# A change to a kernel

A Trainium2 kernel in raw Bass. Each change is traced through the code before it is run; then its result is given, and at the end why.

## The inputs

From the reference program:

~~~python
D_MODEL = 1024
BATCH = 1
SEQ = 256
DEPTH = 4
N_MIXERS = 3
GRID_W = 64
D_FF = 2816
NORM_EPS = 1e-6
HG_HEADS = 8
HG_DK = D_MODEL // HG_HEADS
HG_DV = D_MODEL // HG_HEADS
HG_CHUNK = 16
NA_HEADS = 16
NA_HEAD_DIM = D_MODEL // NA_HEADS
NA_WIN_R = 8
NA_WIN_C = 16
MLA_HEADS = 16
MLA_Q_LORA = 768
MLA_KV_LORA = 256
MLA_NOPE = 64
MLA_ROPE = 32
MLA_V = 64
ROPE_THETA = 10000.0
Q_BLOCK = 128
N_A = (DEPTH + 2) // 3
N_B = (DEPTH + 1) // 3
N_C = DEPTH // 3
NEG_INF = -1e30
DEPTH_2 = 2
HEAD_DIM = 64
CONV_CH = 256
CONV_K = 31
SC_CH = 256
SC_K = 3
SWA_Q_HEADS = 4
SWA_KV_HEADS = 2
WINDOW = 128
BLOCK = 128
FOX_HEADS = 4
N_BUCKETS = 32
MAX_DISTANCE = 128
N_BRANCH = 4
EPS = 1e-6
NEG_INF_2 = -1e30
SWA_COLS = (SWA_Q_HEADS + 2 * SWA_KV_HEADS) * HEAD_DIM
FOX_COLS = 3 * FOX_HEADS * HEAD_DIM + FOX_HEADS
SPLITS = tuple(int(s) for s in np.cumsum(_SIZES)[:-1])
IN_COLS = int(sum(_SIZES))
_drawn_inputs = setup_inputs
def setup_inputs(seed=0):
    out = dict(first_inputs(seed))
    for name, value in second_inputs(seed + 1).items():
        if name != "x":
            out[name + "_2"] = value
    return out
def setup_inputs(seed=0):
    import zlib
    import numpy as np
    out = dict(_drawn_inputs(seed))
    spreads = {}
    factors = {'na_q_norm': 8.0,
     'na_k_norm': 8.0,
     'mla_q_a_norm': 8.0,
     'mla_kv_a_norm': 8.0,
     'mla_q_norm': 8.0,
     'mla_k_norm': 8.0,
     'conf_dw_b_2': 4.549,
     'conf_ln_g_2': 45.752,
     'conf_ln_b_2': 113.125,
     'swa_q_norm_2': 50.442,
     'swa_k_norm_2': 56.626,
     'swa_sink_2': 200.0,
     'fox_q_norm_2': 54.164,
     'fox_k_norm_2': 58.955,
     'ffn2_norm_2': 12.257,
     'rel_bias_2': 49.096,
     'ffn1_norm_2': 8.0,
     'b_forget_2': 28.056,
     'mix_norm_2': 2.68}
    for name, (base, spread) in spreads.items():
        noise = np.random.default_rng([zlib.crc32(name.encode()), seed]).standard_normal(out[name].shape)
        drawn = base * np.exp(spread * noise) if base else spread * noise
        out[name] = __import__('jax').numpy.asarray(drawn.astype(out[name].dtype))
    for name, factor in factors.items():
        out[name] = (out[name] * factor).astype(out[name].dtype)
    return out
~~~

## The kernel

This version passes the check below. Parts that the changes do not touch are left out, as marked.

~~~python
from contextlib import ExitStack
import numpy as np
import concourse.bass as bass
from concourse import mybir
F32 = mybir.dt.float32
F32R = mybir.dt.float32r
BF16 = mybir.dt.bfloat16
U8 = mybir.dt.uint8
ACT = mybir.ActivationFunctionType
ALU = mybir.AluOpType
AX_X = mybir.AxisListType.X
P = 128
T = 256
TT = T // P
D = 1024
KC = D // P
# ... lines 17 to 23 left out
SPARE = 2
TILES = 16
SLAB = TILES * P
NEG = -1e30
HG_HEADS = 8
HG_LAYERS = (0, 3)
HALVES = (1, 2, 4, 8, 16, 32, 64)
GROUP = HG_HEADS // 2
# ... lines 32 to 37 left out
NA_DIM = 64
GRID_W = 64
# ... lines 40 to 43 left out
MLA_KV = 256
NOPE = 64
# ... lines 46 to 51 stand in the diff
MAX_DISTANCE = 128
LAYERS_1 = 4
# ... lines 54 to 58 left out
    at, out = 0, []
    for kind in MIXERS:
# ... lines 61 to 63 left out
        at = ffn2 + FFN_SLABS
        out.append((ffn1, mix, ffn2))
    return out, at
STAGES, SLABS = plan()
def gate_sigmoids():
    done, out = 0, []
    for kind in MIXERS:
# ... lines 71 to 77 left out
PARAMS = {}
def _params():
    at = 0
# ... lines 81 to 93 left out
CONSTS = {}
# ... lines 95 to 102 stand in the diff
    return at
# ... lines 104 to 110 stand in the diff
        return self[sem]
    def now(self, sem):
        return self.get(sem, 0)
def build(nc, W, PRM, CST, START, RPB, XIN, OUT, TOE_ROWS, TOE):
    ctx = ExitStack()
    with ctx:
        def sb(name, shape, dt=F32):
            return ctx.enter_context(nc.sbuf_tensor(name, shape, dt))
        def sem(name):
            return ctx.enter_context(nc.semaphore(name))
        raw = sb("raw", [P, RAW, SLAB])
        high = sb("high", [P, HIGH, SLAB], F32R)
        low = sb("low", [P, LOW, SLAB], F32R)
# ... lines 124 to 129 stand in the diff
        gs = sb("gs", [P, 2, T])
        sg = sb("sg", [P, 2, T])
        ends = sb("ends", [P, 2 * KC, T], F32R)
# ... lines 133 to 135 left out
        rstd = sb("rstd", [P, T])
        rstdT = sb("rstdT", [P, TT])
        var = sb("var", [P, 2, T])
        guess = sb("guess", [P, 2, T])
        newt = sb("newt", [P, 2 * T])
# ... lines 141 to 143 left out
        oml = sb("oml", [P, 2, HG_HEADS])
        noml = sb("noml", [P, 2, HG_HEADS])
        lbt = sb("lbt", [P, 6 * HG_HEADS])
# ... lines 147 to 152 stand in the diff
        gates, ups = wide[:, 0:2], wide[:, 2:4]
# ... lines 154 to 171 left out
        toe_loaded = sem("toe_loaded")
# ... lines 173 to 178 stand in the diff
        lb_max = sem("lb_max")
# ... lines 180 to 183 left out
        evac = sem("evac")
# ... lines 185 to 188 left out
        root_ready = sem("root_ready")
# ... lines 190 to 193 left out
        guess_ready = sem("guess_ready")
        rstd_ready = sem("rstd_ready")
        norm_ready = sem("norm_ready")
# ... lines 197 to 218 left out
        log_ready = sem("log_ready")
        rot_done = sem("rot_done")
        stored = sem("stored")
        def par(name, i=0, n=1, p=P):
            a, _ = PARAMS[name]
            return prm[0:p, a + i:a + i + n]
        def con(name, i=0, n=None, p=P):
            a, w = CONSTS[name]
            return cst[0:p, a + i:a + i + (w if n is None else n)]
        ident = con("ident")
        ones = con("ones")
        def region(at, n=1):
            return work[:, at * KC * T:(at + n) * KC * T]
# ... lines 232 to 259 left out
        hg_o, hg_sq = act3(0), act3(3)
# ... lines 261 to 265 left out
        squares_at = {"na": [bits(8, 2), bits(8, 3)], "branches": [bits(3, 0), bits(3, 1)]}
# ... lines 267 to 272 left out
        ml_krr, ml_sqr, ml_krot = act3(4)[:, 0, :], act3(4)[:, 1:5, :], act3(4)[:, 5, :]
        ml_rkv, ml_rq = act3(4)[:, 6, :], act3(4)[:, 7, :]
        ml_sqk, ml_qg = act3(0)[:, 0, :], act3(1)[:, 0:4, :]
        ml_v = region(6).rearrange("p (a n) -> p a n", a=TT)
        ml_sqn = act3(7)
        br_q, br_k = act3(0)[:, 0:4, :], act3(0)[:, 4:8, :]
        br_v = region(1)[:, 0:TT * 3 * P].rearrange("p (a n) -> p a n", a=TT)
        br_conv = region(1)[:, 768:1280].rearrange("p (a t) -> p a t", a=2)
        br_sq = region(1)[:, 1280:1792].rearrange("p (a t) -> p a t", a=2)
        UPAD, SPAD = CONV_K - 1, SC_K - 1
# ... lines 283 to 289 stand in the diff
        buffers["branches"] = [bits(9, j) for j in range(4)], [bits(3, 1), br_sq]
        br_sc = bits(3, 0)
# ... lines 292 to 298 stand in the diff
            half = SLAB // 2
# ... lines 300 to 307 left out
            def neighbourhood_bias(n):
# ... lines 309 to 312 left out
                sp.dma_start(na_b[rr * GRID_W:(rr + 1) * GRID_W, :, tt, key_row, :], src).then_inc(bias_loaded, 16)
            sp.dma_start(prm[:, :], PRM).then_inc(params_loaded, 16)
            sp.dma_start(x[:, :, :], XIN).then_inc(x_loaded, 16)
            sp.dma_start(raw[:, 0, 0:half], W[0][:, 0:half]).then_inc(first_half, 16)
            sp.dma_start(raw[:, 0, half:SLAB], W[0][:, half:SLAB]).then_inc(slab_loaded[0], 16)
            sp.dma_start(raw[:, 1, :], W[1]).then_inc(slab_loaded[1], 16)
            sp.dma_start(cst[:, :], CST).then_inc(consts_loaded, 16)
# ... lines 320 to 343 left out
        def _(pe):
# ... lines 345 to 431 left out
            def project_tokens(s, n_slabs, cols, k_per_slab):
                out = [bank() for _ in range(TT)]
                k = 0
                for j in range(n_slabs):
                    slab_in(s + j)
                    ks = list(range(k, min(k + k_per_slab, KC)))
                    for i, kk in enumerate(ks):
                        for tt in range(TT):
                            tok = slice(tt * P, (tt + 1) * P)
# ... lines 441 to 552 left out
            def hg(s):
# ... lines 554 to 579 left out
                def level(n, g):
                    half = HALVES[n]
# ... lines 582 to 612 left out
                def output_sums(g):
                    b = stat_bank()
                    for j in range(2):
# ... lines 616 to 622 stand in the diff
                def out_product(s, part, u):
                    if u == 0:
                        slab_in(s)
                    chunks(bank(), s, lambda k: mixed(GROUP * part + k), k_chunks=GROUP, first=8 * u).then_inc(slab_done if u else mid_done, 1)
# ... lines 627 to 637 left out
                def output_spread(q):
                    pe.wait_ge(root_ready, c.up(root_ready))
# ... lines 640 to 645 stand in the diff
                    project(s + 6 + n)
# ... lines 647 to 671 left out
                pe.wait_ge(mix_ready, c.up(mix_ready, GROUP))
# ... lines 673 to 688 left out
            def head_sums(kind, j, b):
# ... lines 690 to 704 stand in the diff
                for j in range(4):
                    spread(q, [(2 * j + i, acc[j][:, i, :]) for i in range(2)])
            def na(s):
# ... lines 708 to 727 left out
                pe.wait_ge(norm_ready, normed + 4)
# ... lines 729 to 734 left out
                pe.wait_ge(norm_ready, c.up(norm_ready, 8))
# ... lines 736 to 740 left out
                pe.wait_ge(ot_ready, ot_base + NA_HEADS // 2)
# ... lines 742 to 750 stand in the diff
                c.up(mix_ready, 9 + 2)
                c.up(norm_ready, 1 + 4 + 2 + 2)
                def up(s):
                    project(s, mixed, k_chunks=6)
                def keys_and_values(s):
                    slab_in(s)
                    for u in range(2):
                        chunks(bank(), s, lambda k: mixed(6 + k), k_chunks=2, first=8 * u).then_inc(mid_done, 1)
                        b = bank()
                        for tt in range(TT):
                            tok = slice(tt * P, (tt + 1) * P)
# ... lines 762 to 768 left out
                        last = nc.tensor.matmul(b[:, i, :], con("rot"), src, start=True, stop=True)
                    last.then_inc(rot_done, 1)
                def key_sums():
                    q, b = n_stat[0] % 2, stat_bank()
# ... lines 773 to 791 stand in the diff
                project(s + 2)
                pe.wait_ge(sq_ready, c.up(sq_ready))
                stats([(ones, ml_sq[:, 6 + i, :]) for i in range(2)])
# ... lines 795 to 798 left out
                pe.wait_ge(norm_ready, norms + 1)
# ... lines 800 to 813 left out
                pe.wait_ge(root_ready, c.up(root_ready))
# ... lines 815 to 818 left out
                for g in range(2):
                    pe.wait_ge(norm_ready, norms + 1 + g + 1)
# ... lines 821 to 828 left out
                ropes = bank()
# ... lines 830 to 955 left out
            def br_scores(h, tt):
                tok = slice(tt * P, (tt + 1) * P)
# ... lines 958 to 966 stand in the diff
                return br_v[:, kt, P + (h - SWA_HEADS) * 64:P + (h - SWA_HEADS) * 64 + 64]
            pe.wait_ge(zeros_ready, 1)
            ot_base = 0
            for layer, kind in enumerate(MIXERS):
                s1, sm, s2 = STAGES[layer]
# ... lines 972 to 976 left out
        def _(act):
# ... lines 978 to 984 left out
            def root(width, rows=P):
                tables("natural_log_exp_and_others")
                q = n_stat[0] % 2
                n_stat[0] += 1
                act.wait_ge(var_ready, c.up(var_ready))
                nc.scalar.activation(guess[0:rows, q, 0:width], var[0:rows, q, 0:width], ACT.Ln).then_inc(act_step, 1)
                act.wait_ge(act_step, c.up(act_step))
                nc.scalar.activation(guess[0:rows, q, 0:width], guess[0:rows, q, 0:width], ACT.Exp, scale=-0.5).then_inc(guess_ready, 1)
# ... lines 993 to 1080 left out
            def hg(s, which, gain):
# ... lines 1082 to 1094 left out
                def keys(n, g):
                    act.wait_ge(tree_ready, b_grown + GROWN[n - 1, g])
                    part = slice(g * GROUP, (g + 1) * GROUP)
# ... lines 1098 to 1147 left out
                for n in range(3, 7):
# ... lines 1149 to 1154 left out
                        output_highs(0)
# ... lines 1156 to 1168 stand in the diff
                c.up(tree_ready, len(GROWN))
# ... lines 1170 to 1176 left out
            def na(s, gain):
# ... lines 1178 to 1180 left out
                for j in range(8):
# ... lines 1182 to 1192 stand in the diff
                step = attention(NA_HEADS, "na", -1.0)
# ... lines 1194 to 1199 left out
            def mla(s, gain):
                def latents(*ks):
                    act.wait_ge(evac, c.up(evac))
                    square(ml_sq[:, ks[0]:ks[0] + 2, :], ml_c[:, ks[0]:ks[0] + 2, :])
                    for k in ks:
                        name, at = ("mla_kva", k - 6) if k >= 6 else ("mla_qa", k)
                        nc.scalar.activation(oh[:, k, :], ml_c[:, k, :], ACT.Identity, scale=par(name, at)).then_inc(ot_high, 1)
# ... lines 1207 to 1223 left out
                for j in range(2):
# ... lines 1225 to 1229 left out
                    if j == 0:
# ... lines 1231 to 1237 stand in the diff
                evacuated_square(ml_sqn[:, 2:4, :], ml_qn[:, 2:4, :])
# ... lines 1239 to 1245 stand in the diff
                evacuated_square(ml_sqn[:, 6:8, :], ml_qn[:, 6:8, :])
                ahead(s + 12)
# ... lines 1248 to 1254 stand in the diff
            def branches(s, gain, l):
# ... lines 1256 to 1259 left out
                for j in range(4):
                    src = (br_q[:, 0:2, :], br_k[:, 0:2, :], br_q[:, 2:4, :], br_k[:, 2:4, :])[j]
                    ahead(s + j)
# ... lines 1263 to 1274 stand in the diff
                sigmoid(sg[:, :, :], gs[:, :, :])
# ... lines 1276 to 1363 left out
            half = SLAB // 2
# ... lines 1365 to 1372 left out
            for layer, kind in enumerate(MIXERS):
                s1, sm, s2 = STAGES[layer]
# ... lines 1375 to 1387 left out
        def _(dve):
# ... lines 1389 to 1392 left out
            def link(ins):
                ins.then_inc(vec_step, 1)
                dve.wait_ge(vec_step, c.up(vec_step))
            def own(ins, signal):
                ins.then_inc(signal, 1)
                dve.wait_ge(signal, c.up(signal))
            def product(s=None):
                n = n_prod[0]
                n_prod[0] += 1
                if s is None:
                    dve.wait_ge(mid_done, c.up(mid_done))
                else:
                    dve.wait_ge(slab_done, s + 1)
                return prod[n % 2]
            def low_of(s, i=None):
                dve.wait_ge(high_ready, s + 1 if i is None else i * TURN + (s + 1))
                v.tensor_tensor(low[:, s % LOW, :], raw[:, s % RAW, :], high[:, s % HIGH, :].bitcast(F32),
                                ALU.subtract).then_inc(low_ready, 1)
# ... lines 1411 to 1415 left out
            def half_low(s, part, signal):
                if s >= LOW:
                    dve.wait_ge(slab_done, s + 1 - LOW)
                cols = slice(part * SLAB // 2, (part + 1) * SLAB // 2)
                v.tensor_tensor(low[:, s % LOW, cols], raw[:, s % RAW, cols], high[:, s % HIGH, cols].bitcast(F32),
                                ALU.subtract).then_inc(signal, 1)
            def variance(width, n, factor=1.0, rows=P):
                q = n_stat[0] % 2
                n_stat[0] += 1
                dve.wait_ge(stat_done, c.up(stat_done))
                v.tensor_scalar(var[0:rows, q, 0:width], stat[q][0:rows, :, :].rearrange("p a t -> p (a t)")[:, 0:width],
                                factor / n, factor * EPS, ALU.mult, ALU.add).then_inc(var_ready, 1)
                c.up(var_ready)
                return q
            def inverse_root(q, width, out=None, signal=None, rows=P):
                dve.wait_ge(guess_ready, c.up(guess_ready))
                y, w, t = guess[0:rows, q, 0:width], var[0:rows, q, 0:width], newt[0:rows, 0:width]
                out = y if out is None else out
                link(v.scalar_tensor_tensor(t, y, -0.5, y, ALU.mult, ALU.mult))
# ... lines 1435 to 1440 stand in the diff
                                       ALU.mult, ALU.subtract).then_inc(xg_ready, 1)
            def split(src, at, n, signal, out=None):
# ... lines 1443 to 1445 left out
            def low_part(chunk, gain):
                dve.wait_ge(xh_ready, c.up(xh_ready))
                v.scalar_tensor_tensor(xl[:, chunk, :], x[:, chunk, :], par(gain, chunk), xh[:, chunk, :].bitcast(F32),
                                       ALU.mult, ALU.subtract).then_inc(xg_ready, 1)
            def token_norm(s, low_early=False):
# ... lines 1451 to 1456 left out
                v.tensor_tensor(sqsum, x_squares[:, 0, :], x_squares[:, 1, :], ALU.add).then_inc(sum_ready, 1)
# ... lines 1458 to 1497 left out
            def ffn(s0, gain, low_early, between=None):
# ... lines 1499 to 1555 left out
                for j in range(4):
# ... lines 1557 to 1561 left out
                    ins = v.scalar_tensor_tensor(pair, acc[j][:, :, :], 0.5, pair, ALU.mult, ALU.add)
# ... lines 1563 to 1572 left out
            def attention(heads, kind, bias=None):
                probs, _ = buffers[kind]
                pairs = heads // 2
                def largest(h):
# ... lines 1577 to 1581 left out
                    for tt in range(TT):
                        added = bias(h, tt)
                        rows = b[:, tt, :].rearrange("p (r k) -> p r k", k=added.shape[-1])
# ... lines 1585 to 1610 left out
            def hg(s, which, gain):
# ... lines 1612 to 1633 left out
                def grow(n, g):
                    half = HALVES[n]
# ... lines 1636 to 1647 left out
                def taken(n, g):
                    half = HALVES[n]
                    nb = half_size // (2 * half)
                    pairs = pairs_of[g]
                    if half < HALVES[-1]:
# ... lines 1653 to 1659 left out
                        last.then_inc(vec_step, 1)
                        c.up(vec_step)
                        total[g] = new
                    if n == 0:
                        dve.wait_ge(copied, b_copied + COPIES["own", g])
# ... lines 1665 to 1676 left out
                def gated_outputs(g):
                    n = TREE_STEP["out", g]
                    dve.wait_ge(vec_step, c.now(vec_step))
                    for i in range(2):
                        b = 2 * g + i
                        dve.wait_ge(sq_ready, c.up(sq_ready))
                        last = v.scalar_tensor_tensor(hg_o[:, 2 * b:2 * b + 2, :], acc[2 * (n % 2) + i][:, :, :],
# ... lines 1684 to 1690 stand in the diff
                        dve.wait_ge(spread_done, c.up(spread_done))
# ... lines 1692 to 1694 left out
                def remainders(g):
                    for pair in (slice(2 * b, 2 * b + 2) for b in (2 * g, 2 * g + 1)):
                        dve.wait_ge(ot_high, c.up(ot_high))
                        v.tensor_tensor(ol[:, pair, :], hg_o[:, pair, :], oh[:, pair, :].bitcast(F32), ALU.subtract).then_inc(mix_ready, 2)
# ... lines 1699 to 1740 left out
                grow(3, 1)
# ... lines 1742 to 1748 stand in the diff
                output_root(q)
# ... lines 1750 to 1762 left out
                lows(s + 19)
# ... lines 1764 to 1770 stand in the diff
                remainders(1)
# ... lines 1772 to 1776 left out
            def na(s, gain):
                token_norm(s)
                def pair(out, m):
                    return out[:, 2 * m:2 * m + 2, :]
# ... lines 1781 to 1798 stand in the diff
                dve.wait_ge(bias_masked, NA_HEADS)
# ... lines 1800 to 1809 left out
            def mla(s, gain):
                def evacuated(out, bank, row):
                    own(v.tensor_tensor(out, bank[:, :, :], over(row, 2), ALU.mult), evac)
                def latent_lows(*ks):
                    for k in ks:
                        name, at = ("mla_kva", k - 6) if k >= 6 else ("mla_qa", k)
                        dve.wait_ge(ot_high, c.up(ot_high))
                        v.scalar_tensor_tensor(ol[:, k, :], ml_c[:, k, :], par(name, at), oh[:, k, :].bitcast(F32),
                                               ALU.mult, ALU.subtract).then_inc(mix_ready, 1)
# ... lines 1819 to 1828 left out
                    own(v.tensor_tensor(gs[:, 0:n, :], b[:, 0:n, :], over(con("sin"), n), ALU.mult), evac)
                    link(v.tensor_tensor(sg[:, 0:n, :], src, over(con("cos"), n), ALU.mult))
                    link(v.tensor_tensor(dst, gs[:, 0:n, :], sg[:, 0:n, :], ALU.add))
                def normed(out, gain, bank, signal=norm_ready):
                    dve.wait_ge(spread_done, c.up(spread_done))
                    if gain is None:
                        ins = v.tensor_tensor(out, out, bank[:, :, :], ALU.mult)
                    else:
                        ins = v.scalar_tensor_tensor(out, out, par(gain), bank[:, :, :], ALU.mult, ALU.mult)
# ... lines 1838 to 1841 left out
                def gained(m):
                    v.tensor_scalar(pair(ml_qg, m), pair(ml_qr, m), par("mla_qr"), None, ALU.mult).then_inc(mix_ready, 1)
# ... lines 1844 to 1864 left out
                for j in range(2):
# ... lines 1866 to 1869 left out
                    if j == 0:
                        rotation(ml_kr[:, 0:1, :], act3(4)[:, 5:6, :], 1)
                        inverse_root(latent_root, T, ml_rq)
                    lows(s + 5 + j)
# ... lines 1874 to 1882 stand in the diff
                for m in range(4):
                    normed(pair(ml_kn, m), "mla_kn", acc[m])
                evacuated(pair(ml_qn, 1), product(s + 9), ml_rq)
                lows(s + 9)
                for g in range(2):
# ... lines 1888 to 1897 stand in the diff
                dve.wait_ge(sq_ready, c.up(sq_ready, 3))
# ... lines 1899 to 1903 left out
                    normed(pair(ml_qn, m), "mla_qn", acc[2 + m])
# ... lines 1905 to 1915 stand in the diff
                    n_prod[0] += 1
                    normed(*((pair(ml_qr, 1), None, b) if j == 0 else (pair(ml_qn, 1 + j), "mla_qn", b)), signal=evac)
# ... lines 1918 to 1920 left out
            def branches(s, l, gain):
                token_norm(s)
                pads = (br_u[:, :, 0:UPAD], br_t[:, :, 0:SPAD])
                for pad in pads:
                    v.memset(pad, 0.0).then_inc(vec_step, 1)
                    c.up(vec_step)
                pairs = [(br_q[:, 0:2, :], f"swq{l}"), (br_k[:, 0:2, :], f"swk{l}"), (br_q[:, 2:4, :], f"fxq{l}"), (br_k[:, 2:4, :], f"fxk{l}")]
                for j in range(5):
# ... lines 1929 to 1952 stand in the diff
                        st, mx, b = small[:, h % 4, :], small[:, 4 + h % 4, 0:2], acc[2 * (i % 2) + h % 2][:, :, :]
# ... lines 1954 to 1958 left out
                                last = v.tensor_tensor_reduce(b[:, tt, :], b[:, tt, :], con("fxmask", tt * T, T), -1.0, -NEG, ALU.add, ALU.min, st[:, tt:tt + 1])
                        if h < SWA_HEADS:
                            link(last)
                            v.tensor_scalar(st[:, 0:2], mx, par(f"sink{l}", h), -1.0, ALU.max, ALU.mult).then_inc(logits_ready, 1)
# ... lines 1963 to 2125 left out
            dve.wait_ge(high_ready, 1)
            half_low(0, 1, low_ready)
# ... lines 2128 to 2134 stand in the diff
                link(v.tensor_tensor(rest, rest, lbt[:, 3 * n:4 * n], ALU.add))
                link(v.tensor_tensor(whole, rest, lbt[:, 0:n], ALU.add))
                link(v.reciprocal(whole, whole))
# ... lines 2138 to 2141 left out
            for layer, kind in enumerate(MIXERS):
                s1, sm, s2 = STAGES[layer]
# ... lines 2144 to 2157 left out
        def _(pool):
# ... lines 2159 to 2165 left out
            for tt in range(TT):
                for h in range(SWA_HEADS):
                    nc.gpsimd.tensor_tensor(toe[:, tt, h, :], toe[:, tt, h, :], start_const[:, SWMASK + tt * T:SWMASK + (tt + 1) * T],
                                            ALU.add).then_inc(toe_masked, 1)
# ... lines 2170 to 2176 left out
                nc.gpsimd.tensor_tensor(b, b, over(con("namask"), 4 * TT), ALU.add).then_inc(bias_masked, 1)
            steps = 0
            gates(SIG_HG[1])
            for l in range(LAYERS_2):
# ... lines 2181 to 2185 left out
                for k in range(1, CONV_K):
# ... lines 2187 to 2189 left out
                    ins = nc.gpsimd.tensor_tensor(out, out, br_tap, ALU.add)
# ... lines 2191 to 2196 left out
def tiles(w, k_chunks, width=P):
# ... lines 2198 to 2200 left out
    at = 0
# ... lines 2202 to 2204 left out
def features(stream, s, w, k_chunks=KC, per_slab=2):
    t = tiles(w, k_chunks)
    for j in range(0, t.shape[0], per_slab):
        fill(stream, s + j // per_slab, [t[n, k] for n in range(j, j + per_slab) for k in range(k_chunks)])
def token_major(stream, s, w, k_per_slab):
    rows = w.reshape(-1, P, w.shape[1])
# ... lines 2211 to 2218 left out
    for i, (kind, f) in enumerate(order):
# ... lines 2220 to 2224 left out
def constants():
    c = np.zeros((P, N_CONSTS), np.float32)
    start = np.zeros((P, N_START), np.float32)
    def put(name, a):
        at, w = CONSTS[name]
# ... lines 2230 to 2241 stand in the diff
        if o % ROPE < half:
            rot[o + half, o] = -1.0
# ... lines 2244 to 2248 left out
    put("cos", np.tile(np.cos(ang.astype(np.float32)), (P // half, 1)))
    put("sin", np.tile(np.sin(ang.astype(np.float32)), (P // half, 1)))
    cols = np.arange(GRID_W)
    first = np.clip(cols - NA_WIN_C // 2, 0, GRID_W - NA_WIN_C)
    inside = (cols[None] >= first[:, None]) & (cols[None] < first[:, None] + NA_WIN_C)
    put("namask", np.tile(np.where(inside, 0.0, NEG), (2, 1))[:, ::-1])
# ... lines 2255 to 2267 left out
    bucket = np.where(d < exact, d, np.minimum(large, BUCKETS - 1))
    hot = np.zeros((BUCKETS, 2 * T))
# ... lines 2270 to 2276 stand in the diff
    return c, start
def layout(z):
    stream = np.zeros((SLABS + SPARE, P, SLAB), np.float32)
    prm = np.zeros((P, N_PARAMS), np.float32)
    def put(name, a):
        at, w = PARAMS[name]
# ... lines 2283 to 2288 stand in the diff
        l2 = layer - LAYERS_1
        if l2 < 0:
# ... lines 2291 to 2300 left out
        kind = MIXERS[layer]
# ... lines 2302 to 2322 left out
        elif kind == "mla":
            w = z["mla_w_in"][0]
            features(stream, sm, np.concatenate([w[:, MLA_Q:D], w[:, :MLA_Q]], axis=1))
            features(stream, sm + 4, np.tile(w[:, D:], (1, P // ROPE)), per_slab=1)
# ... lines 2327 to 2340 left out
        else:
            w = z["w_in_2"][l2]
            cuts = np.cumsum([256, 256, 256, 256, 256, 256, 128, 128, 256, 256, 256, 4])
            c_a, c_b, s_b, s_c, s_x, a_q, a_k, a_v, f_q, f_k, f_v, f_f, gates = np.split(w, cuts, axis=1)
            kk = a_k.reshape(D, 2, 1, 64)
            features(stream, sm, a_q)
# ... lines 2347 to 2353 stand in the diff
            g = np.split(gates, 4, axis=1)
            for at, b in ((12, 1), (17, 2), (21, 3), (27, 0)):
                features(stream, sm + at, g[b])
# ... lines 2357 to 2359 left out
            put(f"dw{l2}", z["conf_dw_2"][l2].reshape(CONV_K, 2, P).transpose(2, 1, 0).reshape(P, -1))
            put(f"sc{l2}", z["sc_conv_2"][l2].reshape(SC_K, 2, P).transpose(2, 1, 0).reshape(P, -1))
            for n, name in (("dwb", "conf_dw_b_2"), ("lng", "conf_ln_g_2"), ("lnb", "conf_ln_b_2")):
# ... lines 2363 to 2369 stand in the diff
    put("na_k", twice(z["na_k_norm"][0]))
    put("mla_qa", by_chunk(z["mla_q_a_norm"][0]))
    put("mla_kva", by_chunk(z["mla_kv_a_norm"][0]))
    for n in "qk":
        g = z[f"mla_{n}_norm"][0]
        put(f"mla_{n}n", twice(g[:NOPE]))
        put(f"mla_{n}r", np.tile(g[NOPE:], 4)[:, None])
    put("relb", z["rel_bias_2"])
    return stream, prm
def kernel(**inputs):
# ... lines 2380 to 2382 left out
    stream, prm = layout(z)
# ... lines 2384 to 2401 left out
~~~

## The check

Each version is built for the chip and then run in the instruction-level simulator with its race detector on. The run must end, and the outputs must be finite and agree with the reference within bounds. A version can fail by a data race, a semaphore race, a deadlock, NaN or inf, wrong values, a read of memory that it has not written, or a refusal by the build. The simulator fills memory that was never written with NaN and refuses most reads of bytes that still belong to an earlier tile. The race detector takes semaphore waits and drains, with what follows from them, as order. Queue order serves between TensorE's matmuls and transposes, except in the row-tile case below; on another engine it does not order a compute instruction's write after an earlier compute instruction's read, whatever the distance. It also counts as data races, when nothing orders them, two engines on one PSUM bank and 32-partition quadrant, reads included; two matmuls from different row tiles of one tiling mode into one bank and quadrant; and two Pool instructions in which different Q7 cores both read or both write the same 16 partitions, the cores being counted from each operand's start partition. A wait on an engine's compute instruction covers its earlier compute instructions. Most reads of SBUF or PSUM bytes last written under another tensor's name are refused, padding included.

## Change 1, to the kernel above

~~~diff
--- before.py
+++ after.py
@@ -46,6 +46,7 @@
 ROPE = 32
 SWA_HEADS = 4
 FOX_HEADS = 4
+FOX_ROWS = 96 + FOX_HEADS
 CONV_K = 31
 SC_K = 3
 BUCKETS = 32
@@ -95,8 +96,8 @@
 def _consts():
     at = 0
     for name, width in (
-        [("ident", P), ("ones", P), ("heads", 38), ("whole", 38), ("ropes", 36), ("spread", 4 * P), ("rot", P)]
-        + [("cos", T), ("sin", T), ("namask", GRID_W), ("fxmask", TT * T), ("select", FOX_HEADS)]
+        [("ident", P), ("ones", P), ("heads", 70), ("whole", 70), ("ropes", 68), ("rot", P)]
+        + [("cos", T), ("sin", T), ("namask", GRID_W), ("fxmask", TT * T), ("pad", 160)]
     ):
         CONSTS[name] = (at, width)
         at += width
@@ -104,7 +105,9 @@
 N_CONSTS = _consts()
 HOT, SWMASK = 0, 2 * T
 LEVELS = SWMASK + TT * T
-N_START = LEVELS + len(HALVES) * P
+PICKS = LEVELS + len(HALVES) * P
+N_PICKS = 4 * P + FOX_HEADS
+N_START = PICKS + N_PICKS
 class Counts(dict):
     def up(self, sem, n=1):
         self[sem] = self.get(sem, 0) + n
@@ -124,6 +127,7 @@
         levels = sb("levels", [P, len(HALVES), P], U8)
         prm = sb("prm", [P, N_PARAMS])
         cst = sb("cst", [P, N_CONSTS])
+        picks = sb("picks", [P, N_PICKS], F32R)
         x = sb("x", [P, KC, T])
         xs = sb("xs", [P, 2, KC, T], F32R)
         xh, xl = xs[:, 0], xs[:, 1]
@@ -147,6 +151,7 @@
         zero16 = sb("zero16", [1, 4 * P], BF16)
         small = sb("small", [P, 8, 8])
         work = sb("work", [P, 10 * KC * T])
+        roots = sb("roots", [P, 2, T], F32R)
         acc = [ctx.enter_context(nc.psum_tensor(f"acc{i}", [P, 2, T], F32)) for i in range(4)]
         wide = ctx.enter_context(nc.psum_tensor("wide", [P, 4, 2, T], F32))
         prod, stat = [wide[:, 0], wide[:, 2]], [wide[:, 1], wide[:, 3]]
@@ -173,6 +178,7 @@
         toe_rows_done = sem("toe_rows_done")
         toe_masked = sem("toe_masked")
         toe_kept = sem("toe_kept")
+        picks_ready = sem("picks_ready")
         zeros_ready = sem("zeros_ready")
         vec_step = sem("vec_step")
         act_step = sem("act_step")
@@ -283,7 +289,8 @@
         br_u = region(2)[:, 0:2 * (T + UPAD)].rearrange("p (a t) -> p a t", a=2)
         br_t = region(2)[:, 572:572 + 2 * (T + SPAD)].rearrange("p (a t) -> p a t", a=2)
         br_sb = region(2)[:, 1088:1600].rearrange("p (a t) -> p a t", a=2)
-        br_x, br_l, br_cum, br_ncum = (region(3)[0:FOX_HEADS, 1024 + i * T:1024 + (i + 1) * T] for i in range(4))
+        br_x, br_l, br_cum, br_ncum = (region(3)[0:FOX_ROWS, 1024 + i * T:1024 + (i + 1) * T] for i in range(4))
+        br_cumr, br_ncumr = roots[0:FOX_ROWS, 0, :], roots[0:FOX_ROWS, 1, :]
         br_g = region(4, 3).rearrange("p (c t) -> p c t", t=T)
         br_m = act3(7)
         br_tap = region(1)[:, 1792:2048]
@@ -292,7 +299,7 @@
         toe = region(8).rearrange("p (a h t) -> p a h t", a=TT, h=SWA_HEADS)
         toe_rows = region(3)[0:SWA_HEADS, 0:2 * T]
         x_squares = act3(2)
-        start_const = region(1)[:, 0:N_START]
+        start_const = region(0, 2)[:, 0:N_START]
         block = ctx.enter_context(nc.Block())
         @block.sync
         def _(sp):
@@ -616,7 +623,7 @@
                         pe.wait_ge(sq_ready, c.up(sq_ready))
                         for i in range(2):
                             at = 2 * j + i
-                            last = nc.tensor.matmul(b[0:32, 0, :], con("whole", 6 - 2 * at, 32), hg_sq[:, GROUP * g + at, :],
+                            last = nc.tensor.matmul(b[0:64, 0, :], con("whole", 6 - 2 * at, 64), hg_sq[:, GROUP * g + at, :],
                                                     start=(at == 0), stop=(at == 3))
                     last.then_inc(stat_done, 1)
                     return (n_stat[0] - 1) % 2
@@ -640,6 +647,7 @@
                     for j in range(2):
                         b = bank()
                         spread(q, [(2 * j + i, b[:, i, :]) for i in range(2)])
+                pe.wait_ge(picks_ready, 1)
                 own_tokens(0)
                 level(0, 0)
                 for n in range(1, 6):
@@ -690,15 +698,14 @@
                 pe.wait_ge(sq_ready, c.up(sq_ready))
                 for i in range(2):
                     g, at = (2 * j + i) // 4, (2 * j + i) % 4
-                    last = nc.tensor.matmul(b[32 * g:32 * g + 32, 0, :], con("heads", 6 - 2 * at, 32), squares_at[kind][j % 2][:, i, :],
+                    last = nc.tensor.matmul(b[64 * g:64 * g + 64, 0, :], con("heads", 6 - 2 * at, 64), squares_at[kind][j % 2][:, i, :],
                                             start=(at == 0), stop=(at == 3))
                 last.then_inc(stat_done if j == 3 else sq_taken, 1)
             def spread(q, chunks_out):
                 for chunk, out in chunks_out:
                     g, at = chunk // 4, chunk % 4
-                    a, _ = CONSTS["spread"]
-                    rows = slice(32 * g, 32 * g + 8)
-                    last = nc.tensor.matmul(out, cst[rows, a + at * P:a + (at + 1) * P], guess[rows, q, 0:T], start=True, stop=True)
+                    rows = slice(64 * g, 64 * g + 64)
+                    last = nc.tensor.matmul(out, picks[rows, at * P:(at + 1) * P], roots[rows, q, :], start=True, stop=True)
                 last.then_inc(spread_done, 1)
             def spread_heads(q):
                 pe.wait_ge(root_ready, c.up(root_ready))
@@ -742,9 +749,8 @@
                 out_projection(s + 12)
             def spread_ropes(q, g, chunks_out):
                 for at, out in chunks_out:
-                    a, _ = CONSTS["spread"]
-                    rows = slice(32 * g, 32 * g + 8)
-                    last = nc.tensor.matmul(out, cst[rows, a + 2 * P * at:a + 2 * P * (at + 1):2], guess[rows, q, 0:T], start=True, stop=True)
+                    rows = slice(64 * g, 64 * g + 64)
+                    last = nc.tensor.matmul(out, picks[rows, 2 * P * at:2 * P * (at + 1):2], roots[rows, q, :], start=True, stop=True)
                 last.then_inc(spread_done, 1)
             def mla(s):
                 mixes, norms = c.now(mix_ready), c.now(norm_ready)
@@ -773,19 +779,19 @@
                     pe.wait_ge(sq_ready, c.up(sq_ready, 5))
                     for g in range(2):
                         for at in range(4):
-                            nc.tensor.matmul(b[32 * g:32 * g + 32, 0, :], con("heads", 6 - 2 * at, 32), ml_sqn[:, 4 * g + at, :],
+                            nc.tensor.matmul(b[64 * g:64 * g + 64, 0, :], con("heads", 6 - 2 * at, 64), ml_sqn[:, 4 * g + at, :],
                                              start=(at == 0), stop=False)
-                        last = nc.tensor.matmul(b[32 * g:32 * g + 32, 0, :], ones[0:ROPE, 0:32], ml_sqk[0:ROPE, :], start=False, stop=True)
+                        last = nc.tensor.matmul(b[64 * g:64 * g + 64, 0, :], ones[0:ROPE, 0:64], ml_sqk[0:ROPE, :], start=False, stop=True)
                     last.then_inc(stat_done, 1)
                     return q
                 def query_sums(half, b, part):
                     pe.wait_ge(sq_ready, c.up(sq_ready))
                     for i in range(2):
                         if part == 0:
-                            nc.tensor.matmul(b[0:32, 0, :], con("ropes", 4 - 4 * i, 32), ml_sqr[:, 2 * half + i, :], start=(i == 0), stop=False)
+                            nc.tensor.matmul(b[0:64, 0, :], con("ropes", 4 - 4 * i, 64), ml_sqr[:, 2 * half + i, :], start=(i == 0), stop=False)
                         else:
                             at = 2 * part - 2 + i
-                            last = nc.tensor.matmul(b[0:32, 0, :], con("heads", 6 - 2 * at, 32), ml_sqn[:, 4 * half + at, :], start=False, stop=(at == 3))
+                            last = nc.tensor.matmul(b[0:64, 0, :], con("heads", 6 - 2 * at, 64), ml_sqn[:, 4 * half + at, :], start=False, stop=(at == 3))
                     if part == 2:
                         last.then_inc(stat_done, 1)
                 opening(s, False)
@@ -958,9 +964,11 @@
                 if h < SWA_HEADS:
                     return [(br_q[half64(h), h // 2, tok], br_k[half64(h), h // 2, :])]
                 g = h - SWA_HEADS
+                rows = slice(64 * (g % 2), 64 * (g % 2) + 32 + FOX_HEADS)
+                pick = picks[rows, 4 * P + g:4 * P + g + 1]
                 return [(br_q[half64(g), 2 + g // 2, tok], br_k[half64(g), 2 + g // 2, :]),
-                        (br_cum[0:FOX_HEADS, tok], con("select", g, 1, FOX_HEADS).to_broadcast([FOX_HEADS, T])),
-                        (con("select", g, 1, FOX_HEADS).to_broadcast([FOX_HEADS, P]), br_ncum[0:FOX_HEADS, :])]
+                        (roots[rows, 0, tok], pick.to_broadcast([32 + FOX_HEADS, T])),
+                        (pick.to_broadcast([32 + FOX_HEADS, P]), roots[rows, 1, :])]
             def br_values(h, kt):
                 if h < SWA_HEADS:
                     return br_v[:, kt, (h // 2) * 64:(h // 2) * 64 + 64]
@@ -1156,13 +1164,13 @@
                     if n == 3:
                         output_squares(0)
                     if n == 4:
-                        root(T, 32)
+                        root(T, 64)
                 c.up(gate_ready)
                 tables("natural_log_exp_and_others")
                 copy(("across", 1), hg_ao)
                 ahead(s + 20)
                 output_squares(1)
-                root(T, 32)
+                root(T, 64)
                 c.up(evac, 4)
                 output_highs(1)
                 ahead(s + 21)
@@ -1182,11 +1190,11 @@
                     ahead(s + j)
                     head_square("na", j, (na_q if j < 4 else na_k)[:, 2 * (j % 4):2 * (j % 4) + 2, :], taken.get(j))
                     if j == 4:
-                        root(T, 64)
+                        root(T, P)
                 c.up(sq_taken, 6)
                 c.up(var_ready)
                 ahead(s + 8)
-                root(T, 64)
+                root(T, P)
                 n_stat[0] += 1
                 c.up(evac, 4)
                 ahead(s + 9, 2)
@@ -1231,7 +1239,7 @@
                         c.up(evac)
                 ahead(s + 7)
                 evacuated_square(ml_sqr[:, 0:2, :], ml_qr[:, 0:2, :])
-                root(T, 64)
+                root(T, P)
                 ahead(s + 8)
                 evacuated_square(ml_sqn[:, 0:2, :], ml_qn[:, 0:2, :])
                 c.up(evac)
@@ -1239,7 +1247,7 @@
                 ahead(s + 9)
                 ahead(s + 10)
                 evacuated_square(ml_sqr[:, 2:4, :], ml_qr[:, 2:4, :])
-                root(T, 32)
+                root(T, 64)
                 ahead(s + 11)
                 evacuated_square(ml_sqn[:, 4:6, :], ml_qn[:, 4:6, :])
                 c.up(evac, 2)
@@ -1248,7 +1256,7 @@
                 c.up(evac, 3)
                 step = attention(MLA_HEADS, "mla")
                 step(0)
-                root(T, 32)
+                root(T, 64)
                 for i in range(1, MLA_HEADS // 2 + 3):
                     step(i)
                 complete(gain, evac, s + 13)
@@ -1263,12 +1271,12 @@
                     head_square("branches", j, src, base + j - 1 if j >= 2 else None)
                 c.up(sq_taken, 3)
                 ahead(s + 4)
-                root(T, 64)
+                root(T, P)
                 ahead(s + 5, 2)
                 act.wait_ge(aux_ready, c.up(aux_ready))
                 nc.scalar.activation(br_l, br_cum, ACT.Exp, scale=-1.0).then_inc(act_step, 1)
                 act.wait_ge(act_step, c.up(act_step))
-                nc.scalar.activation(br_l, br_l, ACT.Ln, bias=con("ones", 0, 1, FOX_HEADS)).then_inc(log_ready, 1)
+                nc.scalar.activation(br_l, br_l, ACT.Ln, bias=con("ones", 0, 1, FOX_ROWS)).then_inc(log_ready, 1)
                 c.up(evac, 1)
                 skip_stat()
                 c.up(evac, 2)
@@ -1435,6 +1443,18 @@
                 link(v.tensor_tensor(t, t, w, ALU.mult))
                 own(v.scalar_tensor_tensor(out, t, 1.5, y, ALU.add, ALU.mult), signal or vec_step)
                 return out
+            def head_roots(q, rows):
+                dve.wait_ge(guess_ready, c.up(guess_ready))
+                y, w, t = guess[0:rows, q, 0:T], var[0:rows, q, 0:T], newt[0:rows, 0:T]
+                link(v.scalar_tensor_tensor(t, y, -0.5, y, ALU.mult, ALU.mult))
+                link(v.tensor_tensor(t, t, w, ALU.mult))
+                v.scalar_tensor_tensor(roots[0:rows, q, :], t, 1.5, y, ALU.add, ALU.mult).then_inc(vec_step, 1)
+                v.scalar_tensor_tensor(y, t, 1.5, y, ALU.add, ALU.mult).then_inc(vec_step, 1)
+                dve.wait_ge(vec_step, c.up(vec_step, 2))
+                for g in range(rows // 64):
+                    part = slice(64 * g + 32, 64 * g + 64)
+                    last = v.tensor_tensor(roots[part, q, :], guess[part, q, 0:T], roots[part, q, :].bitcast(F32), ALU.subtract)
+                own(last, root_ready)
             def next_norm(chunk, gain):
                 link(v.tensor_scalar(xh[:, chunk, :], x[:, chunk, :], par(gain, chunk), None, ALU.mult))
                 v.scalar_tensor_tensor(xl[:, chunk, :], x[:, chunk, :], par(gain, chunk), xh[:, chunk, :].bitcast(F32),
@@ -1684,7 +1704,7 @@
                                                       par(f"hg_g{HG_LAYERS[which]}"), hg_sg[b], ALU.mult, ALU.mult)
                     own(last, mix_taken)
                 def output_root(q):
-                    inverse_root(q, T, signal=root_ready, rows=32)
+                    head_roots(q, 64)
                 def normed_outputs(g):
                     pairs = [slice(2 * b, 2 * b + 2) for b in (2 * g, 2 * g + 1)]
                     for pair in pairs:
@@ -1742,7 +1762,7 @@
                 lows(s + 16)
                 taken(3, 1)
                 gate(17)
-                q = variance(T, P, rows=32)
+                q = variance(T, P, rows=64)
                 grow(4, 1)
                 dve.wait_ge(gate_ready, c.now(gate_ready) + 1)
                 gated_outputs(0)
@@ -1764,7 +1784,7 @@
                 dve.wait_ge(gate_ready, c.up(gate_ready))
                 gated_outputs(1)
                 part_sum(2)
-                q = variance(T, P, rows=32)
+                q = variance(T, P, rows=64)
                 output_root(q)
                 part_sum(3)
                 normed_outputs(1)
@@ -1781,18 +1801,18 @@
                 for j in range(8):
                     scaled(pair(na_q if j < 4 else na_k, j % 4), product(s + j)[:, :, :])
                     if j == 4:
-                        q = variance(T, NA_DIM, rows=64)
+                        q = variance(T, NA_DIM, rows=P)
                     if j == 5:
-                        inverse_root(q, T, signal=root_ready, rows=64)
+                        head_roots(q, P)
                     if j == 7:
                         head_norms([(pair(na_q, m), "na_q") for m in range(4)])
                     lows(s + j)
                 c.up(sq_ready, 8)
                 columns(q)
                 lows(s + 8)
-                k = variance(T, NA_DIM, rows=64)
+                k = variance(T, NA_DIM, rows=P)
                 n_stat[0] += 1
-                inverse_root(k, T, signal=root_ready, rows=64)
+                head_roots(k, P)
                 values(s + 9, na_v, 2 * T, 0)
                 lows(s + 9)
                 head_norms([(pair(na_k, m), "na_k") for m in range(4)])
@@ -1874,9 +1894,9 @@
                 evacuated(pair(ml_qr, 0), product(s + 7), ml_rq)
                 gained(0)
                 lows(s + 7)
-                k = variance(T, NOPE + ROPE, rows=64)
+                k = variance(T, NOPE + ROPE, rows=P)
                 evacuated(pair(ml_qn, 0), product(s + 8), ml_rq)
-                inverse_root(k, T, signal=root_ready, rows=64)
+                head_roots(k, P)
                 lows(s + 8)
                 dve.wait_ge(sq_ready, c.up(sq_ready, 1 + 3 + 1 + 4 + 1))
                 rotation(pair(ml_qg, 0), pair(ml_qr, 0), 2)
@@ -1888,10 +1908,10 @@
                     dve.wait_ge(spread_done, c.up(spread_done))
                     v.tensor_tensor(pair(ml_kr, g), over(ml_krot, 2), acc[g][:, :, :], ALU.mult).then_inc(norm_ready, 1)
                     c.up(norm_ready)
-                q = variance(T, NOPE + ROPE, float(NOPE + ROPE), rows=32)
+                q = variance(T, NOPE + ROPE, float(NOPE + ROPE), rows=64)
                 evacuated(pair(ml_qr, 1), product(s + 10), ml_rq)
                 gained(1)
-                inverse_root(q, T, signal=root_ready, rows=32)
+                head_roots(q, 64)
                 lows(s + 10)
                 evacuated(pair(ml_qn, 2), product(s + 11), ml_rq)
                 lows(s + 11)
@@ -1905,11 +1925,11 @@
                 evacuated(pair(ml_qn, 3), product(s + 12), ml_rq)
                 step = attention(MLA_HEADS, "mla")
                 step(0)
-                q = variance(T, NOPE + ROPE, float(NOPE + ROPE), rows=32)
+                q = variance(T, NOPE + ROPE, float(NOPE + ROPE), rows=64)
                 lows(s + 12)
                 c.up(sq_ready, 2)
                 step(1)
-                inverse_root(q, T, signal=root_ready, rows=32)
+                head_roots(q, 64)
                 step(2)
                 for j in range(3):
                     b = prod[n_prod[0] % 2]
@@ -1929,24 +1949,27 @@
                     if j < 4:
                         scaled(pairs[j][0], product(s + j)[:, :, :])
                     else:
-                        own(v.tensor_tensor(br_x, product(s + 4)[0:FOX_HEADS, 0, :], rstd[0:FOX_HEADS, :], ALU.mult), evac)
+                        own(v.tensor_tensor(br_x, product(s + 4)[0:FOX_ROWS, 0, :], rstd[0:FOX_ROWS, :], ALU.mult), evac)
                     lows(s + j)
                 c.up(sq_ready, 4)
-                q = variance(T, 64, rows=64)
+                q = variance(T, 64, rows=P)
                 columns()
-                inverse_root(q, T, signal=root_ready, rows=64)
+                head_roots(q, P)
                 values(s + 6, br_v, 3 * P)
                 lows(s + 5, 2)
                 head_norms(pairs)
-                link(v.tensor_scalar(br_x, br_x, par(f"bf{l}", 0, 1, FOX_HEADS), None, ALU.add))
+                link(v.tensor_scalar(br_x, br_x, par(f"bf{l}", 0, 1, FOX_ROWS), None, ALU.add))
                 link(v.tensor_scalar(br_ncum, br_x, -1.0, None, ALU.mult))
                 own(v.tensor_tensor(br_cum, br_x, br_ncum, ALU.max), aux_ready)
                 dve.wait_ge(log_ready, c.up(log_ready))
                 link(v.scalar_tensor_tensor(br_x, br_x, 0.0, br_l, ALU.min, ALU.subtract))
-                link(v.tensor_tensor_scan(br_l, con("ones", 0, 1, FOX_HEADS).to_broadcast([FOX_HEADS, T]), br_x, 0.0, ALU.mult, ALU.add))
-                v.tensor_scalar(br_cum, br_l, 1.0, None, ALU.mult).then_inc(vec_step, 1)
-                c.up(vec_step)
-                own(v.tensor_scalar(br_ncum, br_l, -1.0, None, ALU.mult), norm_ready)
+                link(v.tensor_tensor_scan(br_l, con("ones", 0, 1, FOX_ROWS).to_broadcast([FOX_ROWS, T]), br_x, 0.0, ALU.mult, ALU.add))
+                link(v.tensor_copy(br_cumr, br_l))
+                for at in (32, 96):
+                    part = slice(at, at + FOX_HEADS)
+                    last = v.tensor_tensor(br_cumr[part, :], br_l[part, :], br_cumr[part, :].bitcast(F32), ALU.subtract)
+                link(last)
+                own(v.tensor_scalar(br_ncumr, br_cumr.bitcast(F32), -1.0, None, ALU.mult), norm_ready)
                 probs, _ = buffers["branches"]
                 def largest(i):
                     for h in (2 * i, 2 * i + 1):
@@ -2128,7 +2151,8 @@
             def tables_of_start():
                 dve.wait_ge(consts_loaded, 16)
                 dve.wait_ge(start_loaded, 16)
-                link(v.tensor_copy(levels.rearrange("p n t -> p (n t)"), start_const[:, LEVELS:N_START]))
+                link(v.tensor_copy(levels.rearrange("p n t -> p (n t)"), start_const[:, LEVELS:PICKS]))
+                own(v.tensor_copy(picks[:, :], start_const[:, PICKS:N_START]), picks_ready)
                 dve.wait_ge(lb_exp, 1)
                 rest, whole = lbt[:, 4 * n:5 * n], lbt[:, 5 * n:6 * n]
                 link(v.tensor_tensor(rest, lbt[:, n:2 * n], lbt[:, 2 * n:3 * n], ALU.add))
@@ -2230,12 +2254,15 @@
         c[:a.shape[0], at:at + a.shape[1]] = a
     i = np.arange(P)
     t = np.arange(T)
+    def twice_wide(n):
+        cols = np.arange(n)[None]
+        return np.where(cols >= 32 + n - 64, cols - 32, cols)
     put("ident", np.eye(P))
     put("ones", np.ones((P, P)))
-    put("heads", (i[:, None] // 64 + 6 == np.arange(38)[None]) * 1.0)
-    put("whole", (np.arange(38)[None] // 2 == 3) * np.ones((P, 1)))
-    put("spread", (i[:, None] % 32 == np.arange(4 * P)[None] // 64) * 1.0)
-    put("ropes", (i[:, None] // ROPE + 4 == np.arange(36)[None]) * 1.0)
+    put("heads", (i[:, None] // 64 + 6 == twice_wide(70)) * 1.0)
+    put("whole", (twice_wide(70) // 2 == 3) * np.ones((P, 1)))
+    start[:, PICKS:PICKS + 4 * P] = i[:, None] % 32 == np.arange(4 * P)[None] // 64
+    put("ropes", (i[:, None] // ROPE + 4 == twice_wide(68)) * 1.0)
     half = ROPE // 2
     rot = np.zeros((P, P))
     for o in range(P):
@@ -2270,7 +2297,7 @@
     for dd in range(P):
         hot[bucket[dd], T - 1 + dd] = 1.0
     start[:BUCKETS, HOT:HOT + 2 * T] = hot
-    put("select", np.eye(FOX_HEADS))
+    start[:, PICKS + 4 * P:N_START] = i[:, None] % 32 == np.arange(FOX_HEADS)[None]
     for n, h in enumerate(HALVES):
         start[:, LEVELS + n * P:LEVELS + (n + 1) * P] = ((i[:, None] // (2 * h) == i[None] // (2 * h))
                                                          & (i[:, None] // h % 2 != i[None] // h % 2))
@@ -2283,6 +2310,11 @@
         prm[:a.shape[0], at:at + a.shape[1]] = a
     def by_chunk(a):
         return a.reshape(-1, P).T
+    def rows_twice(a):
+        wide = np.zeros((a.shape[0], P), np.float32)
+        for at in range(0, P, 32):
+            wide[:, at:at + FOX_HEADS] = a
+        return wide
     def twice(a):
         return np.concatenate([a, a])[:, None]
     for layer, (s1, sm, s2) in enumerate(STAGES):
@@ -2347,7 +2379,7 @@
             features(stream, sm + 1, np.concatenate([kk, kk], axis=2).reshape(D, 256))
             features(stream, sm + 2, f_q)
             features(stream, sm + 3, f_k)
-            features(stream, sm + 4, np.concatenate([f_f, np.zeros((D, P - FOX_HEADS), np.float32)], axis=1), per_slab=1)
+            features(stream, sm + 4, rows_twice(f_f), per_slab=1)
             token_major(stream, sm + 5, np.concatenate([a_v, f_v], axis=1), 5)
             for n, a in enumerate((c_b, c_a, s_c, s_x, s_b)):
                 features(stream, sm + 7 + n, a)
@@ -2363,7 +2395,7 @@
                 put(f"{n}{l2}", by_chunk(z[name][l2]))
             for n, name in (("swq", "swa_q_norm_2"), ("swk", "swa_k_norm_2"), ("fxq", "fox_q_norm_2"), ("fxk", "fox_k_norm_2")):
                 put(f"{n}{l2}", twice(z[name][l2]))
-            put(f"bf{l2}", z["b_forget_2"][l2][:, None])
+            put(f"bf{l2}", rows_twice(z["b_forget_2"][l2][None]).T)
             put(f"sink{l2}", np.tile(z["swa_sink_2"][l2][None], (P, 1)))
     put("hg_lb", by_chunk(z["hg_lb_logits"]))
     put("na_q", twice(z["na_q_norm"][0]))
~~~

### Trace

1. The diff, hunk by hunk.
 - FOX_ROWS = 100 is new.
 - CONSTS: heads 38→70, whole 38→70, ropes 36→68. `spread` and `select` go, `pad` 160 comes.
 - PICKS and N_PICKS = 516 lengthen N_START.
 - New SBUF `picks` [128, 516] F32R and `roots` [128, 2, 256] F32R. New semaphore `picks_ready`.
 - `br_x` to `br_ncum` grow to 100 rows. `br_cumr` and `br_ncumr` are views of `roots`. `start_const` moves to regions 0 and 1.
 - PE: the sums write 64 partitions instead of 32, at 64*g. The spreads read `picks` and `roots`. `br_scores` takes 36 rows of `roots`. PE waits on picks_ready.
 - ACT: `root` heights 32→64 and 64→128. The log works on 100 rows.
 - DVE: new `head_roots`, with callers in hg, na, mla and branches. The forget path writes rounded and remainder rows. `tables_of_start` copies `picks`.
 - Host: doubled columns in the constants, the PICKS columns, and `rows_twice`.

2. Constants. `twice_wide(70)` maps columns from 38 on to column-32, so `heads` has ones at columns 6, 7 and 38, 39. With `con("heads", 6 - 2 * at, 64)` and at=0, columns 6..69 give output rows 0, 1 and 32, 33. At=3 starts at 0 and gives rows 6, 7 and 38, 39. The end 6+64=70 fits. `whole` is the same with `// 2 == 3`. `ropes` has n=68, threshold 36, ones at 4..7 and 36..39; slices start at 4 and 0 and end at 68 at most. Every group thus carries each head sum twice, 32 rows apart. This closes.

3. Is every row that `variance(..., rows=P)` reads written? For g=0 and 1 the sums write partitions 0..63 and 64..127, which fills 128 rows. The hg and mla query sums write 0..63 and use rows=64. Unused rows hold 0, so var is a positive epsilon and Ln and Exp stay finite. Closed.

4. `picks`. PICKS = 512+512+896 = 1920, and N_START = 2436, which needs two regions of 2048 columns. `own(v.tensor_copy(picks[:, :], start_const[:, PICKS:N_START]), picks_ready)` comes after the start_loaded wait. PE has `pe.wait_ge(picks_ready, 1)` in hg before its first spread, and the first mixer is an hg layer (HG_LAYERS is 0 and 3). The row pattern `i % 32 == col // 64` selects high row h and low row 32+h together. The copy into F32R holds only 0 and 1. Closed. The guards on early use of region 0 against Pool's SWMASK reads are in omitted lines, so that stays open.

5. Space. `picks` adds 2064 bytes and `roots` 2048. The constants lose 628 columns and gain 368, so 1040 bytes go. Net growth is 3072 bytes per partition; the total cannot be formed, because RAW, HIGH and others are left out.

6. The spreads. rows = 0..63 or 64..127, with stationary `picks` and moving `roots`, both F32R with 64 rows at the same start partition. The output is a whole 128-partition half bank in fp32. The operands are legal: SBUF in, PSUM out. The stride-2 `2 * P * at:2 * P * (at + 1):2` stays within 512 columns. Closed.

7. `br_scores`. For g odd, `br_q[half64(g)...]` and `rows` both start at partition 64; for g even both start at 0. Rows 32..35 and 96..99 hold the remainder, since `for at in (32, 96)` covers exactly those. `pick` is one column, 512+g, within 516. Rows 4..31 meet zeros in `pick` and hold finite data, because `rows_twice` gives zero weights and a zero bias there. The values come out as high plus low. Closed.

8. Forget path order. `link(v.tensor_copy(br_cumr, br_l))` is awaited. The two remainders go to disjoint partitions. `link(last)` covers the earlier one, as a wait on an engine's compute instruction covers its earlier compute instructions. `br_ncumr` is then written and awaited through norm_ready. The in-place subtraction reads and writes the same elements within one instruction. Do the writes to `roots` clash with PE's spreads? `head_norms(pairs)` has come first, and its `normed`-style waits on spread_done cover PE's reads, though its body is left out. No fault is visible.

9. `head_roots`, one call with rows=64, q=0. The sequence on DVE:
 - wait on guess_ready;
 - `link(... t, y, -0.5, y ...)`, awaited;
 - `link(... t, t, w ...)`, awaited;
 - A: `v.scalar_tensor_tensor(roots[0:rows, q, :], t, 1.5, y, ALU.add, ALU.mult).then_inc(vec_step, 1)`, which reads t and y = guess[0:64, 0, 0:256];
 - B: `v.scalar_tensor_tensor(y, t, 1.5, y, ALU.add, ALU.mult).then_inc(vec_step, 1)`, which reads t and y and writes y;
 - `dve.wait_ge(vec_step, c.up(vec_step, 2))`.

10. Is B's write of `guess` ordered after A's read of `guess`? Between A and B stands no wait and no drain. A's increment is only awaited after B has been issued, through the wait for both. The check does not count queue order on VectorE for a write after an earlier read, whatever the distance. The Trainium skill's VectorE page also says that the per-op DRAIN is a start-to-start gap and not a data-visibility fence. A reads 64 by 256 elements that B overwrites, so the two accesses overlap fully and nothing orders them.

11. Could another wait order them? The former helper `inverse_root` has one final instruction writing `out`, awaited by `own`, so the in-place case there involved a single instruction. In `head_roots` the separate earlier reader of y, A, is new. The wait with `c.up(vec_step, 2)` protects only the following subtraction on partitions 32..63. Nothing else touches vec_step between A and B. The finding stands, for every call.

12. The rest of `head_roots`: with rows=128, g = 0 and 1 give parts 32..63 and 96..127. The subtraction reads `guess` and `roots` after both completed. `own(last, root_ready)` signals once, matching one `pe.wait_ge(root_ready, ...)`. Values would be right in program order.

13. Weighing. The arithmetic, the constants, the operand legality and the semaphore counts agree. Space and the reuse of region 0 cannot be settled from the printed lines. The certain fault is the unordered pair A and B on `guess`, first met in layer 0's hg mixer at `output_root(q)`, on every schedule. The forecast is a data race reported by the detector.

Verdict before the run: it fails with a data race (chance of passing: 10 in 100).

### Result

The version passed the check. It also gave the right result on a Trainium2 chip.

## Why change 1 passed

A near version failed with a data race:

~~~text
PsumBankConflict: PSUM bank conflict (core 0): PE WRITE(acc1) and the earlier PE WRITE(acc1) both use PSUM bank 1, partitions 0-31, and nothing orders them: the earlier instruction is PE instruction #16290 and engine PE is only synchronized with PE instructions through #16188. PSUM collision: two Tensor Engine matmuls from different row tiles (stationary operands at SBUF partitions 64 and 0, tiling mode 64x128) write the same PSUM bank quadrant (partitions 0-127 and 0-127) without ordering. The PE array runs different row tiles of one tiling mode concurrently; on trn2 this is NRT error 1004 (PSUM_COLLISION) at 4 or more fp32 columns per matmul and silently wrong sums at 1-2 columns.
[cut]
~~~

From that version to this one:

~~~diff
--- before.py
+++ after.py
@@ -47,5 +47,5 @@
 SWA_HEADS = 4
 FOX_HEADS = 4
-FOX_ROWS = 32 + FOX_HEADS
+FOX_ROWS = 96 + FOX_HEADS
 CONV_K = 31
 SC_K = 3
@@ -965,8 +965,9 @@
                     return [(br_q[half64(h), h // 2, tok], br_k[half64(h), h // 2, :])]
                 g = h - SWA_HEADS
-                pick = picks[0:FOX_ROWS, 4 * P + g:4 * P + g + 1]
+                rows = slice(64 * (g % 2), 64 * (g % 2) + 32 + FOX_HEADS)
+                pick = picks[rows, 4 * P + g:4 * P + g + 1]
                 return [(br_q[half64(g), 2 + g // 2, tok], br_k[half64(g), 2 + g // 2, :]),
-                        (br_cumr[:, tok], pick.to_broadcast([FOX_ROWS, T])),
-                        (pick.to_broadcast([FOX_ROWS, P]), br_ncumr)]
+                        (roots[rows, 0, tok], pick.to_broadcast([32 + FOX_HEADS, T])),
+                        (pick.to_broadcast([32 + FOX_HEADS, P]), roots[rows, 1, :])]
             def br_values(h, kt):
                 if h < SWA_HEADS:
@@ -1965,5 +1966,8 @@
                 link(v.tensor_tensor_scan(br_l, con("ones", 0, 1, FOX_ROWS).to_broadcast([FOX_ROWS, T]), br_x, 0.0, ALU.mult, ALU.add))
                 link(v.tensor_copy(br_cumr, br_l))
-                link(v.tensor_tensor(br_cumr[32:FOX_ROWS, :], br_l[32:FOX_ROWS, :], br_cumr[32:FOX_ROWS, :].bitcast(F32), ALU.subtract))
+                for at in (32, 96):
+                    part = slice(at, at + FOX_HEADS)
+                    last = v.tensor_tensor(br_cumr[part, :], br_l[part, :], br_cumr[part, :].bitcast(F32), ALU.subtract)
+                link(last)
                 own(v.tensor_scalar(br_ncumr, br_cumr.bitcast(F32), -1.0, None, ALU.mult), norm_ready)
                 probs, _ = buffers["branches"]
@@ -2294,5 +2298,5 @@
         hot[bucket[dd], T - 1 + dd] = 1.0
     start[:BUCKETS, HOT:HOT + 2 * T] = hot
-    start[:32 + FOX_HEADS, PICKS + 4 * P:N_START] = i[:32 + FOX_HEADS, None] % 32 == np.arange(FOX_HEADS)[None]
+    start[:, PICKS + 4 * P:N_START] = i[:, None] % 32 == np.arange(FOX_HEADS)[None]
     for n, h in enumerate(HALVES):
         start[:, LEVELS + n * P:LEVELS + (n + 1) * P] = ((i[:, None] // (2 * h) == i[None] // (2 * h))
@@ -2309,5 +2313,5 @@
     def rows_twice(a):
         wide = np.zeros((a.shape[0], P), np.float32)
-        for at in (0, 32):
+        for at in range(0, P, 32):
             wide[:, at:at + FOX_HEADS] = a
         return wide
~~~

The easiest place to break is `br_scores`, where three matmuls add up in one `acc` bank. Each bias matmul has 36 contraction rows, and the message names a 64x128 tiling mode. `br_q[half64(g), ...]` starts at partition 64 for odd g. The line `rows = slice(64 * (g % 2), 64 * (g % 2) + 32 + FOX_HEADS)` puts `roots` and `picks` on the same start, so all three share a row tile and TensorE queue order serves.

The near version read `picks[0:FOX_ROWS, ...]` and `br_cumr` from partition 0 for every g. Its message gives stationary operands at 64 and 0 writing acc1; the pair is likely in h = 5 (g = 1, i = 2). The rule is in the check and the message, and the Trainium skill's PSUM page reports the same collision measured. The other hunks fill rows 64..67 and 96..99, which the odd heads now read.

Before the change the select operands had 4 rows at partition 0. What protected that version was likely a smaller tiling mode, since the rule counts row tiles of one mode.

The pair in `head_roots` was not reported, and the chip gave the right result. B reads and writes `y` at the same elements, in the order A reads them.

The trace in hindsight. Step 10 is wrong as a forecast. It took "a write after an earlier read" as decisive for A and B on `guess`, step 11 upheld it for every call, and step 13 called the fault certain on every schedule. The run reported nothing there, although the check's wording reads as covering it; why the detector let it through is not shown. The stale reads the skill's VectorE page measured are read-after-write, which this is not. What the print does show is that B, `v.scalar_tensor_tensor(y, t, 1.5, y, ALU.add, ALU.mult)`, itself reads each element of `y` before overwriting it, on the pattern A uses; step 10 did not weigh that.

Step 7 noted that both operands start at 64 for odd g, but closed it as arithmetic and never asked about row tiles. Step 6 likewise tested operand legality only. The slice with `64 * (g % 2)`, beside `half64(g)`, shows that the start partition was the point. Step 3's "Unused rows hold 0" is false for `key_sums`, where `ones[0:ROPE, 0:64]` adds the squares in `ml_sqk` to all 64 rows; that sum is not negative, so the step's conclusion still holds.

To carry over. When a change widens the contraction rows of matmuls that accumulate in one PSUM bank, compare their start partitions and tiling mode: different row tiles of one mode collide in one bank and quadrant when no wait or drain orders them, and queue order does not help.
